# A change to a kernel

A Trainium2 kernel in raw Bass. Each change is traced through the code before it is run; then its result is given, and at the end why.

## The inputs

From the reference program:

~~~python
D_MODEL = 1024
BATCH = 1
SEQ = 512
DEPTH = 1
GRID_W = 64
CTX_LEN = 256
DN_HEADS = 4
DN_DK = 128
DN_DV = 128
DN_QK = DN_HEADS * DN_DK
DN_WIDTH = DN_HEADS * DN_DV
DN_CONV_DIM = 2 * DN_QK + DN_WIDTH
SHORT_CONV = 7
CHUNK = 64
CF_CH = 512
CF_K = 31
D_MIX = DN_WIDTH + CF_CH
OFF_Z = DN_CONV_DIM
OFF_BA = OFF_Z + DN_WIDTH
OFF_CF = OFF_BA + 4 * DN_HEADS
D_IN = OFF_CF + 2 * CF_CH
N_EXPERTS = 64
TOP_K = 6
N_GROUPS = 8
TOPK_GROUPS = 4
D_EXPERT = 256
D_SHARED = 256
ROUTED_SCALE = 2.5
MOE_BLOCK = 128
EPS = 1e-6
SSM_GROUP = 16
SSM_WIDTH = D_MODEL // 2
SSM_GROUPS = SSM_WIDTH // SSM_GROUP
SSM_STATE = 64
CONV_WIDTH = D_MODEL
CONV_K = 3
D_FF = 4 * D_MODEL
NORM_EPS = 1e-6
DT_MIN = 1e-3
DT_MAX = 1e-1
SPLIT_SIZES = (SSM_WIDTH, CONV_WIDTH, CONV_WIDTH, CONV_WIDTH, D_MODEL, D_MODEL)
IN_COLS = sum(SPLIT_SIZES)
SPLIT_POINTS = tuple(int(v) for v in np.cumsum(SPLIT_SIZES)[:-1])
_drawn_inputs = setup_inputs
def setup_inputs(seed=0):
    out = dict(first_inputs(seed))
    for name, value in second_inputs(seed + 1).items():
        if name != "x":
            out[name + "_2"] = value
    return out
def setup_inputs(seed=0):
    import zlib
    import numpy as np
    out = dict(_drawn_inputs(seed))
    spreads = {}
    factors = {'c_ctx': 3.91,
     'cf_ln_g': 2.912,
     'cf_ln_b': 3.62,
     'norm_mix_g_2': 3.038,
     'b_in_2': 3.031,
     'lam_re_2': 64.0,
     'lam_im_2': 38.272,
     'log_dt_2': 39.616,
     'ssm_b_re_2': 54.24,
     'ssm_b_im_2': 54.4,
     'ssm_c_re_2': 54.728,
     'ssm_c_im_2': 53.432,
     'conv_b_2': 24.565,
     'norm_mlp_g_2': 12.962,
     'norm_final_g_2': 8.083,
     'ssm_d_2': 8.0}
    for name, (base, spread) in spreads.items():
        noise = np.random.default_rng([zlib.crc32(name.encode()), seed]).standard_normal(out[name].shape)
        drawn = base * np.exp(spread * noise) if base else spread * noise
        out[name] = jnp.asarray(drawn.astype(out[name].dtype))
    for name, factor in factors.items():
        out[name] = (out[name] * factor).astype(out[name].dtype)
    return out
~~~

## The kernel

This version passes the check below. Parts that the changes do not touch are left out, as marked.

~~~python
import concourse.bass as bass
from concourse import mybir
from contextlib import ExitStack
F32 = mybir.dt.float32
U32 = mybir.dt.uint32
I32 = mybir.dt.int32
ALU = mybir.AluOpType
ACT = mybir.ActivationFunctionType
AX = mybir.AxisListType
P = 128
D = 1024
KD = D // P
T_X, T_C = 512, 256
# ... lines 14 to 28 left out
N_EXP, TOP_K, N_GRP, GRP, KEEP_GRP = 64, 6, 8, 8, 4
# ... lines 30 to 58 left out
def build(nc, a, out, h2d, yd):
    ctx = ExitStack()
    with ctx:
# ... lines 62 to 64 left out
        def S(name):
            if name not in sems:
                sems[name] = nc.alloc_semaphore(f"{PHASES[phase[0]]}_{name}")
            return sems[name]
        top = [0]
        def at(off, n):
            assert off + n <= 53184, (off, n)
            top[0] = max(top[0], off + n)
            return arena[:, off:off + n]
        bank = [ctx.enter_context(nc.psum_tensor(f"bank{i}", [P, 512], F32)) for i in range(8)]
        WCH = KD * 512
# ... lines 76 to 85 left out
        XR_AT = o
# ... lines 87 to 92 left out
        MR_AT = o
        o += 4 * D
        SZ_AT = o
# ... lines 96 to 102 left out
        ones = at(o, P); o += P
        upto = at(o, 2 * P).rearrange("p (d c) -> p d c", d=2); o += 2 * P
        lvlc = at(o, 2 * 2 * CHUNK).rearrange("p (d l c) -> p d l c", d=2, l=2)
        kdf = at(o + 256, 48).rearrange("p (d t h) -> p d t h", d=2, t=NT)
        dif = at(o + 304, SUB * SUB).rearrange("p (i j) -> p i j", i=SUB)
        pair = at(o + 768, 4 * CHUNK).rearrange("p (d w c) -> p d w c", d=2, w=2)
        negm = at(o + 1024, 2 * CHUNK).rearrange("p (d c) -> p d c", d=2)
        gcs_all = at(o + 1152, 48).rearrange("p (d t h) -> p d t h", d=2, t=NT)
        glx = at(o + 1200, 96).rearrange("p (c t d h) -> p c t d h", c=2, t=NT, d=2)
        eg_all = at(o + 1296, 48).rearrange("p (d t h) -> p d t h", d=2, t=NT)
        bge = at(o + 1344, 48).rearrange("p (d t h) -> p d t h", d=2, t=NT)
        swap = at(o + 1392, P)
# ... lines 115 to 121 stand in the diff
        R2 = [2 * WCH + 512 * i for i in range(8)]
        TA = [tmpA + 512 * i for i in range(12)]
        TE = [TB + 512 * i for i in range(11)]
        def blocks(*offs):
            return [at(off, 512) for off in offs]
        cbqd = blocks(TE[8], TE[9])
        ett1 = blocks(TE[2], TE[3])
        mm_ = blocks(TE[4], TE[5])
        kbg = blocks(TE[0], TE[1])
        MR = [MR_AT + 512 * i for i in range(8)]
        R1 = [WCH + 2048 + 512 * i for i in range(4)]
        itlt = {0: blocks(MR[0], MR[1]), 1: blocks(MR[2], MR[3]), 2: blocks(R1[0], R1[1]), 5: blocks(R1[2], R1[3]),
                3: blocks(R2[0], R2[1]), 4: blocks(R2[2], R2[3])}
        xy_homes = [blocks(TE[7], TE[10]), [o_acc[:, 2, :], o_acc[:, 3, :]], blocks(TA[9], TE[6]), blocks(MR[0], MR[1])]
        xy = [xy_homes[i] for i in (0, 1, 2, 0, 3, 2)]
        vb = [blocks(R2[4], R2[5]), blocks(TA[7], TA[8])]
        kd = [blocks(R2[6], R2[7]), blocks(TA[0], TA[1])]
        wT = blocks(TA[2], TA[3])
        qdT = [blocks(TA[4], TA[5]), blocks(TA[10], TA[11])]
# ... lines 141 to 163 left out
        cs = take(16).rearrange("p (k s) -> p k s", k=KD)
# ... lines 165 to 189 left out
        rst = at(MR[2], 512)
# ... lines 191 to 201 left out
        csp = at(TB + 4928, KD * 32).rearrange("p (k c) -> p k c", k=KD)
        parts = [at(TB + 3904 + 512 * i, 512) for i in range(2)]
# ... lines 204 to 208 left out
        rslot = [at(SZ_AT, WCH), at(XR_AT, WCH)]
# ... lines 210 to 216 left out
            return ap.to_broadcast(shape)
        MODC = [8, 12, 0, 4]
        LOADS = [("wmod", 2), ("wmod", 3), ("wmod", 0), ("wmod", 1)] + [("win", j) for j in (1, 2, 4, 5, 3)] + [("wout", 0)]
        SLOTS = [0, 2, 0, 2, 2, 0, 1, 2, 0, 0]
        NTH = [SLOTS[:n + 1].count(SLOTS[n]) for n in range(10)]
        NTH[6] = 2
        OF_WIN = 3
        WOUT = 9
        CBANK = [0, 5, 6, 7]
        PAIRS = [((0, p), (1, [1, 0, 5, 4, 3, 2][p])) for p in range(6)]
        MIX = [(0, 7), (6, 1), (2, 5), (4, 3)]
        TILES = [0, 1, 2, 5, 3, 4]
# ... lines 229 to 234 stand in the diff
        zeros = at(MR_AT, 1040)
        SQ = CHUNK * CHUNK + CHUNK
        SET = 8 * HEADS * SQ
        lt_d = [yd[64 + 130 * s:64 + 130 * s + 130, :].rearrange("r d -> (r d)") for s in range(3)]
        XY = CHUNK * 2 * CHUNK + CHUNK
        xy_d = [yd[454 + 260 * s:454 + 260 * s + 260, :].rearrange("r d -> (r d)") for s in range(3)]
        def lower_rows(t, d, c):
            s, i = PAIR_OF[t]
            z0 = ((2 * d + i) * 2 + c) * HEADS * SQ
            v = lt_d[s][z0:z0 + HEADS * SQ].rearrange("(h z) -> h z", h=HEADS)
            return v[:, 0:CHUNK * CHUNK].rearrange("h (i j) -> i h j", j=CHUNK)
        def diagonal(flat, z0, pitch):
            n = (pitch + 1) * SUB
            v = flat[z0:z0 + 64 * n].rearrange("(q z) -> q z", q=64)
            return v[:, 0:SUB * pitch].rearrange("q (i j) -> q i j", j=pitch)
        def lower_diagonal(s, d):
            return diagonal(lt_d[s], d * SET // 2, CHUNK)[:, :, 0:SUB]
        def inverse_diagonal(s, d, x):
            return diagonal(xy_d[s], d * 4 * HEADS * XY, 2 * CHUNK)[:, :, CHUNK * x:CHUNK * x + SUB]
        def inverse_rows(t, d, c):
            s, i = PAIR_OF[t]
# ... lines 256 to 262 stand in the diff
        def gate_bank(g):
            return bank[0] if g == 2 else bank[5 + g % 2]
        def tok(t):
            s = t * P if t < NT_C else PAD + t * P
            return slice(s, s + P)
        def end_phase():
            nc.all_engine_barrier()
            nc.clear_and_free_semaphores(list(sems.values()))
            nc.all_engine_barrier()
            sems.clear()
            phase[0] += 1
        with nc.Block() as block:
            @block.sync
            def _(sp):
                sp.dma_start(cs, a["cT"]).then_inc(S("c_in"), 16)
# ... lines 278 to 285 left out
                    if before:
                        sp.wait_ge(*spent(before[-1]))
                    elif SLOTS[n] == 1:
                        sp.wait_ge(S("qkv_mm"), 4)
                    name, j = LOADS[n]
                    sp.dma_start(ring[SLOTS[n]], a[name][j]).then_inc(S(f"w_in{SLOTS[n]}"), 16)
                def win0(half):
                    cs_ = slice(256 * half, 256 * half + 256)
                    sp.dma_start(ring[1].rearrange("p (k c) -> p k c", k=KD)[:, :, cs_],
                                 a["win"][0].rearrange("p (k c) -> p k c", k=KD)[:, :, cs_]).then_inc(S(("win0_in", "w_in1")[half]), 16)
                def rload(r):
                    if r == 1:
# ... lines 298 to 308 stand in the diff
                sp.dma_start(cols, a["cols"]).then_inc(S("cols_in"), 16)
                wload(1)
                win0(0)
                wload(2)
                wload(3)
                win0(1)
                sp.dma_start(x_raw[:, 0:NT_C, :], a["ctx"].rearrange("(t p) d -> p t d", p=P)).then_inc(S("ctx_in"), 16)
                sp.dma_start(rowb, a["rows"][0:16].partition_broadcast(P)).then_inc(S("row_in"), 16)
                sp.dma_start(mrb, a["b_mod_row"].rearrange("(p c) -> p c", c=32)).then_inc(S("mb_in"), 16)
                rload(0)
                wload(4)
                wload(5)
                rload(1)
                wload(6)
                sp.wait_ge(S("ident"), 1)
                for s in range(3):
                    for x in range(2):
                        sp.dma_start(xy_d[s][x * 130 * D:(x + 1) * 130 * D].rearrange("(p c) -> p c", p=P), zeros).then_inc(S("zero_out"), 16)
                for r in range(2, 8):
                    rload(r)
                    rstore(r - 2)
                wload(7)
                rstore(6)
# ... lines 332 to 338 stand in the diff
                sp.wait_ge(S("mrs_out"), 16)
                def lower_out(f):
                    t = TILES[f]
                    for d in range(2):
                        sp.wait_ge(S("lt"), 2 * f + d + 1)
                        for c in range(2):
                            sp.dma_start(lower_rows(t, d, c), hw(itlt[t][d])[rows64(c), :, 1, :]).then_inc(S("lt_out"), 16)
                def blocks_in(s):
                    if s >= 1:
                        sp.wait_ge(S("solved"), s)
                    sp.wait_ge(S("lt_out"), 16 * 8 * (s + 1))
                    for d in range(2):
# ... lines 351 to 417 left out
            def _(pe):
# ... lines 419 to 421 left out
                def quarters(b, w):
                    for step in range(2):
                        for j in range(4):
                            k = 2 * j + step
                            mm = pe.matmul(b[32 * j:32 * j + 32, :], csp[:, k, :], w[:, k, :], start=(step == 0), stop=(step == 1))
                    return mm
                def modcol_turned(n):
# ... lines 429 to 431 left out
                    for m in range(4):
                        mm = pe.transpose(bank[7][:, m * P:(m + 1) * P], parts[n % 2][:, m * P:(m + 1) * P], ident)
# ... lines 434 to 444 left out
                pe.wait_ge(S("cs"), 1)
                quarters(bank[5], arrived(0)).then_inc(S("modcol_mm"), 1)
# ... lines 447 to 451 left out
                quarters(bank[6], arrived(1)).then_inc(S("modcol_mm"), 1)
# ... lines 453 to 462 left out
                quarters(bank[6], w).then_inc(S("modcol_mm"), 1)
# ... lines 464 to 468 left out
                quarters(bank[6], w).then_inc(S("modcol_mm"), 1)
# ... lines 470 to 485 left out
                for m in range(2):
                    mm = pe.transpose(bank[7][:, m * P:(m + 1) * P], parts[0][:, m * P:(m + 1) * P], ident)
# ... lines 488 to 503 left out
                    pe.wait_ge(S("wbap"), 1)
                    for step in range(2):
                        for j in range(4):
                            k = 2 * j + step
                            pe.matmul(bank[0][32 * j:32 * j + 32, :], wbap[:, k, :], hT[:, k, T_C:], start=(step == 0), stop=(step == 1))
                    for step in range(2):
                        for j in range(4):
                            k = 2 * j + step
                            mm = pe.matmul(bank[7][32 * j:32 * j + 32, 0:T_C], wbap[:, k, :], hT[:, k, 0:T_C], start=(step == 0), stop=(step == 1))
                    mm.then_inc(S("bap_mm"), 1)
                def heads_in():
                    pe.wait_ge(S("ba_part"), 2)
                    for t in range(NT):
# ... lines 517 to 526 stand in the diff
                    bx, bcx = bank[3 - 2 * (m % 2)], bank[4 - 2 * (m % 2)]
                    if m >= 5:
                        pe.wait_ge(S("qkv_cp"), m - 1)
                    for k in range(KD):
                        lhs = w[:, k, (m % 4) * P:(m % 4 + 1) * P]
                        mm = pe.matmul(bx[:, 0:T_X], lhs, hT[:, k, T_C:], start=(k == 0), stop=(k == KD - 1))
                        if m == 4:
                            pe.wait_ge(S("hT_c"), k + 1)
                        mm = pe.matmul(bcx[:, 0:T_C], lhs, hT[:, k, 0:T_C], start=(k == 0), stop=(k == KD - 1))
                    mm.then_inc(S("qkv_mm"), 1)
                    if m == 4:
# ... lines 538 to 544 stand in the diff
                    if ks[0] == 0:
                        if g <= 1:
                            pe.wait_ge(S("mr_part"), 7 + g)
                        elif g == 2:
                            pe.wait_ge(S("ba"), 1)
                        elif g >= 10:
                            pe.wait_ge(S("z"), g - 9)
                        elif g % 2 == 1:
                            pe.wait_ge(S("cfs"), (g - 1) // 2)
                        else:
                            pe.wait_ge(S("yc"), 1 if g == 4 else g // 2)
                    for k in ks:
                        mm = pe.matmul(b[:, :], w[:, k, (g % 4) * P:(g % 4 + 1) * P], hT[:, k, T_C:],
# ... lines 558 to 588 left out
                def front(f):
# ... lines 590 to 593 left out
                    for d in range(2):
                        pe.wait_ge(S("cb"), 2 * f + d + 1)
                        for c in range(2):
                            r = rows64(c)
                            mm = pe.matmul(bank[3 + d][r, :], ones[r, 0:CHUNK], cbqd[d][r, :], start=True, stop=True)
# ... lines 599 to 614 left out
                def cumulated():
# ... lines 616 to 619 left out
                    for c in range(2):
                        pe.matmul(bank[4][:, 48 + 48 * c:96 + 48 * c], ones[rows64(c), :], gg[rows64(c), :, :, :], start=True,
# ... lines 622 to 751 left out
                for p in range(1, 6):
# ... lines 753 to 759 left out
                    if p == 1:
                        pe.wait_ge(S("cv_a"), 60)
                        pe.wait_ge(S("z"), 3)
                        for j in range(4):
                            mm = pe.matmul(bank[5][:, :], ones, cv[:, j, :], start=(j == 0), stop=(j == 3))
                        mm.then_inc(S("cf_sum"), 1)
                    if p == 2:
                        pe.wait_ge(S("cf_sq"), 4)
                        for j in range(4):
                            mm = pe.matmul(bank[5][:, :], ones, sq_cf[:, j, :], start=(j == 0), stop=(j == 3))
# ... lines 770 to 837 left out
            def _(act):
                act.wait_ge(S("c_in"), 16)
                act.wait_ge(S("consts"), 2)
                act.activation(csp[:, :, 0:2], cs, ACT.Silu).then_inc(S("cs"), 1)
                def square(out_, t):
                    act.activation(out_, x_raw[:, t, :], ACT.Square, accum_out=ss[:, t:t + 1]).then_inc(S("ss"), 1)
                def col_part(n):
# ... lines 845 to 847 left out
                    act.activation(parts[n % 2], bank[5 if n == 0 else 6][:, :], ACT.Copy).then_inc(S("part"), 1)
                def scaled(k):
                    act.wait_ge(S("xtp_mm"), k + 1)
                    act.activation(hT[:, k, T_C:], bank[1 + k % 4][:, :], ACT.Copy, scale=scg[:, k, 0:1]).then_inc(S("hT_a"), 1)
# ... lines 852 to 860 left out
                act.activation(rt[:, NT_C:NT], ss[:, NT_C:NT], ACT.Sqrt, scale=1.0 / D, bias=eps1).then_inc(S("rt"), 1)
# ... lines 862 to 881 left out
                act.activation(parts[0][:, 0:2 * P], bank[6][:, 0:2 * P], ACT.Copy).then_inc(S("qb_part"), 1)
                def context_norm():
                    act.wait_ge(S("ctx_in"), 16)
                    for t in range(NT_C):
                        square(junk_c[t], t)
                    act.wait_ge(S("ss"), NT)
                    act.activation(rt[:, 0:NT_C], ss[:, 0:NT_C], ACT.Sqrt, scale=1.0 / D, bias=eps1).then_inc(S("rt"), 1)
                def context_rows():
                    for k in range(KD):
                        act.wait_ge(S("ctp_mm"), k // 2 + 1)
                        act.activation(hT[:, k, 0:T_C], bank[CBANK[k // 2]][:, (k % 2) * T_C:(k % 2 + 1) * T_C], ACT.Identity,
                                       scale=scg[:, k, 1:2], bias=mc[:, k, 1:2]).then_inc(S("hT_c"), 1)
                def row_part(r):
                    act.wait_ge(S("modrow_mm"), r + 1)
                    if r == 0:
# ... lines 897 to 907 stand in the diff
                            act.wait_ge(S("conv"), m - 1)
                        px = padb[m % 2][:, 2 * PAD + T_C:2 * PAD + T_C + T_X]
                        if m == 0:
                            act.wait_ge(S("qb"), 1)
                        if m < 2:
                            ins = act.activation(px, bank[(0, 5)[m]][:, 0:T_X], ACT.Identity, bias=qb[:, m:m + 1])
                        elif m < 4:
                            ins = act.activation(px, bank[m - 1][:, 0:T_X], ACT.Copy)
                        else:
                            act.activation(px, bank[3 - 2 * (m % 2)][:, 0:T_X], ACT.Copy)
                            ins = act.activation(padb[m % 2][:, PAD:PAD + T_C], bank[4 - 2 * (m % 2)][:, 0:T_C], ACT.Copy)
                        ins.then_inc(S("qkv_cp"), 1)
                    if m == 1:
# ... lines 921 to 932 stand in the diff
                        act.activation(sz[:, g - 8, :], gate_bank(g)[:, :], ACT.Silu).then_inc(S("z"), 1)
                    elif g % 2 == 1:
                        act.wait_ge(S("zcf_mm"), g + 1)
                        if g >= 3:
                            act.wait_ge(S("yc"), (g - 1) // 2)
                        act.activation(sg_t, bank[6][:, :], ACT.Sigmoid).then_inc(S("cfs"), 1)
                def decayed(f):
                    for d in range(2):
                        act.wait_ge(S("dd"), 2 * f + d + 1)
                        if f >= 1:
                            act.wait_ge(S("lt"), 2 * f - 1 + d)
                        act.activation(hw(mm_[d])[:, :, 0, :], h4(ett1[d][:, 0:BLK]), ACT.Exp).then_inc(S("ex"), 1)
# ... lines 945 to 955 left out
                for i in range(NT):
# ... lines 957 to 963 left out
                    act.activation(vt[:, t, :], bank[2][:, :], ACT.Copy).then_inc(S("vt"), 1)
                    act.wait_ge(S("ssq"), i + 1)
                    act.activation(rq[:, 0:4], ssq[:, 0:4], ACT.Sqrt, bias=eps1).then_inc(S("rq"), 1)
                    act.activation(rq[:, 4:8], ssq[:, 4:8], ACT.Sqrt, scale=float(P), bias=epsP).then_inc(S("rq"), 1)
# ... lines 968 to 971 left out
                    ins = act.activation(qkvT[:, 4:8, tok(t)], h4(bank[3][:, :]), ACT.Copy)
                    if t >= NT_C:
                        ins = act.activation(qkvT[:, 0:4, tok(t)], h4(bank[4][:, :]), ACT.Copy)
# ... lines 975 to 981 left out
                def inner(n):
                    act.wait_ge(S("ws_mm"), n + 1)
                    act.activation(vn, bank[4][:, :], ACT.Copy).then_inc(S("vn"), 1)
                def out_copy(q, j):
                    act.wait_ge(S("o_mm"), 2 * (q - 2) + j + 1)
                    act.activation(o_acc[:, mix_of(q, j), :], bank[5][:, :], ACT.Copy).then_inc(S("o_ev"), 1)
                def queries(l, p):
# ... lines 989 to 991 left out
                    act.activation(qdT[p % 2][l], bank[1 + 2 * l][:, :], ACT.Copy).then_inc(S(f"qdT{l}"), 1)
                def level_t(l, p, n):
                    act.wait_ge(S(f"t1_mm{l}"), 2 * p + n + 1)
                    act.activation(ett1[l][:, BLK:], bank[2 * l][:, BLK:], ACT.Copy).then_inc(S(f"t1{l}"), 1)
                def scaled_keys(l, p):
# ... lines 997 to 1000 left out
                    for h in range(HEADS):
                        ins = act.activation(kbg[l][:, hd(h)], kn[:, t, hd(h)], ACT.Identity, scale=bge[:, d, t, h:h + 1])
                    ins.then_inc(S(f"kbg{l}"), 1)
                def scaled_values(l, p):
# ... lines 1005 to 1007 left out
                    for h in range(HEADS):
                        ins = act.activation(vb[p % 2][l][:, hd(h)], vt[:, t, hd(h)], ACT.Identity, scale=beta[:, t, d, h:h + 1])
                    ins.then_inc(S(f"vb{l}"), 1)
                def weights(l, p):
                    act.wait_ge(S(f"wT_mm{l}"), p + 1)
                    act.activation(wT[l][:, 0:BLK], bank[2 * l][:, 0:BLK], ACT.Copy)
                    act.activation(wT[l][:, BLK:], bank[1 + 2 * l][:, 0:BLK], ACT.Copy).then_inc(S(f"wT{l}"), 1)
                for p in range(6):
# ... lines 1016 to 1049 left out
                    if p == 2:
# ... lines 1051 to 1053 left out
                        act.activation(rst, bank[5][:, :], ACT.Sqrt, scale=1.0 / 512, bias=eps1).then_inc(S("cf_rt"), 1)
                    if p >= 4:
                        for l in range(2):
                            act.wait_ge(S(f"qd{l}"), 4)
                        for j in (2 * p - 8, 2 * p - 7):
                            act.wait_ge(S("cfn"), j + 1)
                            act.activation(heads[:, 4 + j, :], cen[:, j, :], ACT.Silu, scale=col("cf_g", j), bias=col("cf_lb", j)).then_inc(S("cfh"), 1)
# ... lines 1061 to 1063 left out
                def rooted(n, of):
                    act.wait_ge(S("ossq"), n)
                    act.activation(so[:, 4 * of.start:4 * of.stop], so[:, 4 * of.start:4 * of.stop], ACT.Sqrt, scale=1.0 / P, bias=eps1).then_inc(S("orq"), 1)
# ... lines 1067 to 1074 left out
                def turned_out(t, half):
                    act.wait_ge(S("h2T_mm"), 2 * t + half + 1)
                    act.activation(h2T[:, 4 * half:4 * half + 4, t * P:(t + 1) * P], bank[half][:, :].rearrange("p (k c) -> p k c", k=4),
                                   ACT.Copy).then_inc(S("h2T"), 1)
                for t in range(NT_X):
# ... lines 1080 to 1084 left out
                    act.activation(rt[:, t:t + 1], ss[:, t:t + 1], ACT.Sqrt, scale=1.0 / D, bias=eps1).then_inc(S("hrt"), 1)
# ... lines 1086 to 1092 left out
            def _(dve):
                count = {}
                def link(ins, signal="dve_chain"):
                    count[signal] = count.get(signal, 0) + 1
                    ins.then_inc(S(signal), 1)
                    dve.wait_ge(S(signal), count[signal])
# ... lines 1099 to 1101 left out
                dve.memset(csp, 0.0).then_inc(S("consts"), 1)
# ... lines 1103 to 1109 left out
                dve.tensor_reduce(pick16, ident.rearrange("p (j c) -> p c j", j=4)[:, 0:16, :], AX.X, ALU.add)
# ... lines 1111 to 1116 left out
                def modcol(n):
# ... lines 1118 to 1120 left out
                    dve.tensor_reduce(o4, v[:, :, 0:2, :], AX.X, ALU.add).then_inc(S("modcol_rd"), 1)
# ... lines 1122 to 1149 left out
                dve.tensor_reduce(qb.rearrange("p (m r) -> p m r", r=1), v[:, :, 0:1, :], AX.X, ALU.add).then_inc(S("qb"), 1)
# ... lines 1151 to 1175 left out
                def head_gates():
# ... lines 1177 to 1180 left out
                    for t in range(NT):
                        ins = dve.tensor_tensor(g1[:, t, :, :], ba[:, t, :, 1, :], db[:, 0, :, :], ALU.add)
# ... lines 1183 to 1186 left out
                for m in range(12):
# ... lines 1188 to 1200 left out
                    for i in range(1, CONV_K):
                        ins = dve.scalar_tensor_tensor(out=ac, in0=pd[:, lo + i:lo + i + n], scalar=col("conv_w", m * CONV_K + i),
# ... lines 1203 to 1229 left out
                def masked(f):
# ... lines 1231 to 1236 left out
                    for d in range(2):
                        dve.wait_ge(S("mb"), 2 * f + d + 1)
                        if t >= NT_C:
                            ins = dve.tensor_tensor(itlt[t][d], bank[7][:, :], mm_[d], ALU.mult)
                        else:
                            ins = dve.tensor_tensor(hw(itlt[t][d])[:, :, 1, :], hw(bank[7][:, :])[:, :, 1, :], hw(mm_[d])[:, :, 1, :], ALU.mult)
# ... lines 1243 to 1246 left out
                for t in range(NT):
                    ins = dve.scalar_tensor_tensor(out=gg[:, t, :, :], in0=g1[:, t, :, :], scalar=-1.0, in1=na[:, 0, :, :],
# ... lines 1249 to 1253 left out
                for c in range(2):
                    for d in range(2):
                        r = rows64(c)
                        ins = dve.tensor_tensor(kdf[r, d, :, :], glx[r, c, :, d, :], gcs_all[r, d, :, :], ALU.subtract)
                ins.then_inc(S("gcs"), 1)
                nsq = 0
                for i in range(NT):
# ... lines 1261 to 1263 left out
                    dve.tensor_reduce(ssq[:, 0:4], h4(sq_t[0]), AX.X, ALU.add)
                    if t >= NT_C:
                        nsq += 1
                        dve.wait_ge(S("sq"), nsq)
                        dve.tensor_reduce(ssq[:, 4:8], h4(sq_t[1]), AX.X, ALU.add).then_inc(S("ssq"), 1)
                    else:
                        dve.memset(ssq[:, 4:8], 1.0).then_inc(S("ssq"), 1)
                    if i >= 1:
                        decay(i - 1)
                    dve.wait_ge(S("rq"), 2 * (i + 1))
                    link(dve.reciprocal(rq2, rq))
                    r3 = rq2.rearrange("p (a h o) -> p a h o", a=2, o=1)
                    ins = dve.tensor_tensor(h4(kn[:, t, :]), h4(bank[1][:, :]), bc(r3[:, 0, :, :], [P, 4, P]), ALU.mult)
                    if t >= NT_C:
                        ins = dve.tensor_tensor(h4(qn[:, t - NT_C, :]), h4(bank[0][:, :]), bc(r3[:, 1, :, :], [P, 4, P]), ALU.mult)
                    ins.then_inc(S("kqn"), 1)
                    if i >= 1:
# ... lines 1281 to 1290 stand in the diff
                            ins = dve.scalar_tensor_tensor(out=bge[:, d, :, :], in0=beta[:, :, d, :], scalar=-1.0, in1=eg_all[:, d, :, :],
                                                           op0=ALU.mult, op1=ALU.mult)
                        ins.then_inc(S("bge"), 1)
                    if i >= 1:
                        for _ in range(5):
                            conv()
                    if i == 0:
                        gated(0)
                        gated(1)
                    elif i % 2 == 0:
                        gated(i // 2 + 1)
                decay(NT - 1)
                scaled_decay(NT - 1)
                masked(NT - 1)
                dve.memset(state.rearrange("p d c -> p (d c)"), 0.0)
                def carry(q, j):
# ... lines 1307 to 1311 left out
                    for l in range(2):
# ... lines 1313 to 1316 left out
                        for h in range(HEADS):
                            ins = dve.scalar_tensor_tensor(out=state[:, l, hd(h)], in0=state[:, l, hd(h)], scalar=glx[:, c, t, d, h:h + 1],
# ... lines 1319 to 1367 left out
                def summed(n, of):
                    dve.wait_ge(S("osq"), n)
                    dve.tensor_reduce(so[:, 4 * of.start:4 * of.stop], sq4[:, 512 * of.start:512 * of.stop].rearrange("p (g c) -> p g c", c=P), AX.X,
# ... lines 1371 to 1416 left out
            def _(pool):
                pool.memset(ident, 0.0)
                pool.memset(zeros, 0.0)
                pool.memset(ones, 1.0)
# ... lines 1421 to 1463 left out
                def chunks(f):
                    t = TILES[f]
                    for d in range(2):
                        if f >= 1:
                            pool.wait_ge(S("grow"), 2 * f - 1 + d)
                        for w in range(2):
                            v = h4(cbqd[d][:, w * BLK:(w + 1) * BLK])
                            ins = pool.tensor_tensor(v, bc(pair[:, d, w:w + 1, :], [P, 4, CHUNK]),
# ... lines 1472 to 1501 left out
                def chained(ins):
                    nm[0] += 1
                    ins.then_inc(S("mk"), 1)
                    pool.wait_ge(S("mk"), nm[0])
                def solve(s):
# ... lines 1507 to 1514 left out
                    else:
                        pool.wait_ge(S("qd1"), 1)
                    chained(pool.tensor_copy(upper[64:P], upper_in[64:P].rearrange("p i j -> p j i")))
                    chained(pool.tensor_copy(z, unit))
                    for k in range(SUB - 1, 0, -1):
                        n = SUB - k
                        chained(pool.tensor_tensor(dif[:, 0:k, 0:n], bc(upper[:, 0:k, k:k + 1], [P, k, n]), bc(z[:, k:k + 1, k:], [P, k, n]), ALU.mult))
                        chained(pool.tensor_tensor(z[:, 0:k, k:], z[:, 0:k, k:], dif[:, 0:k, 0:n], ALU.subtract))
                    pool.tensor_copy(zt, z.rearrange("p i j -> p j i")).then_inc(S("solved"), 1)
                def prepared(p):
                    for n in range(2):
                        for l in range(2):
# ... lines 1527 to 1532 stand in the diff
                pool.wait_ge(S("gg"), 1)
                pool.wait_ge(S("beta"), 1)
                for h in range(2):
                    pool.wait_ge(S(f"mr_out{h}"), 16 * 4)
                for f in range(4):
                    chunks(f)
                solve(0)
                chunks(4)
                chunks(5)
                prepared(0)
                solve(1)
                prepared(1)
# ... lines 1545 to 1609 left out
        c16 = {nm: tk(16) for nm in ("dt", "mag", "th", "r", "sn", "sh", "cs", "qre", "qim", "nqre", "nqim", "er", "ei", "den", "a", "b", "c", "d")}
# ... lines 1611 to 1636 left out
        def load_moe(sp):
# ... lines 1638 to 1681 left out
            for t in range(NT_X):
# ... lines 1683 to 1687 left out
                rows_t = yd[t * P * TOP_K:(t + 1) * P * TOP_K, :].rearrange("(p k) d -> p (k d)", k=TOP_K)
# ... lines 1689 to 1697 left out
        def moe_pe(pe):
# ... lines 1699 to 1710 left out
            for t in range(NT_X):
                for t2 in range(t):
                    pe.matmul(bank[4][:, t * N_EXP:(t + 1) * N_EXP], ones, ra[8][:, t2 * N_EXP:(t2 + 1) * N_EXP],
# ... lines 1714 to 1716 left out
            for t in range(NT_X):
                pe.matmul(bank[4][:, 256:256 + N_EXP], ones, ra[8][:, t * N_EXP:(t + 1) * N_EXP], start=(t == 0), stop=(t == 3))
            for t in range(NT_X):
                mm = pe.matmul(bank[4][0:N_EXP, 320:321], ra[8][:, t * N_EXP:(t + 1) * N_EXP], ones[:, 0:1], start=(t == 0), stop=(t == 3))
# ... lines 1721 to 1733 left out
            pe.matmul(bank[4][:, 0:NCOL], ones[0:N_EXP, :], expT[0:N_EXP, :], start=True, stop=True)
            pe.matmul(bank[4][:, NCOL:2 * NCOL], ones[0:N_EXP, :], offT[0:N_EXP, :], start=True, stop=True).then_inc(S("off_mm"), 1)
# ... lines 1736 to 1881 left out
        def moe_act(act):
            act.activation(ra[0], bank[3][:, 0:256], ACT.Tanh, scale=0.5).then_inc(S("th"), 1)
# ... lines 1884 to 1886 left out
            for c in range(3):
                act.wait_ge(S("tr_mm"), c + 1)
                act.activation(trT[c][0:N_EXP, :], bank[1 + c][0:N_EXP, :], ACT.Copy).then_inc(S("trc"), 1)
            def listed(n):
                w(act, "row_mm", n + 1)
                w(act, "ix_mm", n)
                act.activation(ixrow, bank[7][:, 0:P], ACT.Copy).then_inc(S("ixrow"), 1)
            def widen(n, h):
                for c in range(2):
                    w(act, "xt_mm", 2 * n + c + 1)
                    act.activation(xgT[h][:, 4 * c:4 * c + 4, :], bank[1 + c][:, :].rearrange("p (k c) -> p k c", k=4), ACT.Copy).then_inc(S("xgT"), 1)
# ... lines 1898 to 1912 left out
            act.activation(c16["sh"], c16["r"], ACT.Sin, scale=0.5, bias=zero1).then_inc(S("sin"), 1)
            def turned_out(t, c):
                act.wait_ge(S("xn1_mm"), 2 * t + c + 1)
                for k in range(4):
                    act.activation(tail_xnT[:, 4 * c + k, t * P:(t + 1) * P], bank[2 * t + c][:, k * P:(k + 1) * P], ACT.Copy, scale=col2("g2", 4 * c + k))
            act.wait_ge(S("scattered"), 1)
            for t in range(NT_X):
# ... lines 1920 to 1928 left out
                act.activation(xr[:, t, :], xs[:, t, :], ACT.Copy, scale=tail_rs[:, t, 0:1]).then_inc(S("tail_xr"), 1)
# ... lines 1930 to 1933 left out
        def moe_dve(dve):
            count = {}
            def link(ins, signal="dve_route"):
                count[signal] = count.get(signal, 0) + 1
                ins.then_inc(S(signal), 1)
                dve.wait_ge(S(signal), count[signal])
# ... lines 1940 to 1942 left out
            def choose(val, m8, k, seg, gt, eq, cnt, cum, n):
# ... lines 1944 to 1946 left out
                dve.tensor_reduce(cnt, v4(gt), AX.X, ALU.add)
# ... lines 1948 to 1977 left out
            dve.tensor_reduce(rsm[10][:, 0:4], v4(ra[10]), AX.X, ALU.add)
# ... lines 1979 to 1998 left out
            dve.tensor_reduce(ixsum, ident.rearrange("p (t c) -> p c t", t=4)[:, 0:8, :], AX.X, ALU.add)
# ... lines 2000 to 2024 left out
            dve.tensor_reduce(rank, tmp, AX.X, ALU.add)
            link(dve.tensor_tensor(excl, ov, less, ALU.mult))
            link(dve.tensor_reduce(exc, excl, AX.X, ALU.add))
# ... lines 2028 to 2030 left out
            link(dve.tensor_reduce(grp, tmp, AX.X, ALU.add))
# ... lines 2032 to 2034 left out
            link(dve.tensor_reduce(rsm[13][:, 8:9], rsm[13][:, 0:8], AX.X, ALU.add))
# ... lines 2036 to 2165 left out
            link(dve.tensor_tensor(c["cs"], c["sh"], c["sh"], ALU.mult))
            link(dve.tensor_scalar(c["cs"], c["cs"], -2.0, 1.0, ALU.mult, ALU.add))
            dve.tensor_copy(pw[0][0], c["cs"])
            dve.tensor_copy(pw[0][1], c["sn"])
            dve.tensor_tensor(c["ei"], c["mag"], c["sn"], ALU.mult)
            link(dve.tensor_tensor(c["er"], c["mag"], c["cs"], ALU.mult))
# ... lines 2172 to 2182 left out
            dve.tensor_tensor(lam[0], c["mag"], c["cs"], ALU.mult)
# ... lines 2184 to 2230 left out
        def moe_pool(pool):
# ... lines 2232 to 2254 left out
            def scatter(n, h):
# ... lines 2256 to 2258 left out
                pool.indirect_dma_start(yd, bass.IndirectOffsetOnAxis(ap=sidx[h], axis=0), yb[h], None,
# ... lines 2260 to 2380 left out
        with nc.Block() as block:
# ... lines 2382 to 2468 left out
            def _(pe):
# ... lines 2470 to 2576 left out
                for i in range(20):
# ... lines 2578 to 2584 left out
                    sums = (xnsum, xnsum, cvsum, zsum, zsum)[kind]
# ... lines 2586 to 2611 left out
                    block(b[2], s1, sums[0], True, False)
                    block(b[3], s3, sums[2], True, False)
# ... lines 2614 to 2618 left out
                    block(b[1], s2, sums[1], True, True)
# ... lines 2620 to 2622 left out
                    block(b[3], a22, sums[3], False, True)
# ... lines 2624 to 2780 left out
            def _(act):
# ... lines 2782 to 2789 left out
                def push_turned(q):
# ... lines 2791 to 2793 left out
                    act.activation(pushT[:, 0], bank[4][:, :].rearrange("p (s c) -> p s c", s=4), ACT.Copy)
                    act.activation(pushT[:, 1], bank[5][:, :].rearrange("p (s c) -> p s c", s=4), ACT.Copy).then_inc(S("pushT"), 1)
                def to_ends(q):
# ... lines 2797 to 2799 left out
                    for s in range(4):
                        ins = act.activation(ends[:, :, s, :], bank[4 + s][:, 0:2 * P].rearrange("p (r n) -> p r n", r=2), ACT.Copy)
                    ins.then_inc(S("ends"), 1)
                def lags(q):
# ... lines 2804 to 2807 left out
                    for s in range(4):
                        rows = slice(32 * s, 32 * s + 32)
                        ins = act.activation(lag[q % 2][rows, :, rows], bank[6][rows, 0:P].rearrange("p (m c) -> p m c", m=STEP), ACT.Copy)
# ... lines 2811 to 2815 left out
                for s in range(NS):
                    u = U0 + s
                    b0, b1, b2, b3 = tri_bank
                    if u % 3 == 2:
                        act.wait_ge(S("tv"), u // 3 + 1)
                        for j in (2 * (u // 3), 2 * (u // 3) + 1):
                            act.activation(cvT[:, j, :], cvp[j % 2][:, 2:514], ACT.Identity, scale=col2("conv_w2", 3 * j + 2),
# ... lines 2823 to 2826 left out
                    act.activation(t1s, b0, ACT.Copy).then_inc(S("t1s"), 1)
# ... lines 2828 to 2830 left out
                    act.activation(t5s, b2, ACT.Copy).then_inc(S("t5s"), 1)
# ... lines 2832 to 2853 left out
                for i in range(20):
# ... lines 2855 to 2861 left out
                    act.activation(j1s[i % 2], b[0][:, 0:HT], ACT.Copy).then_inc(S("j1s"), 1)
                    act.wait_ge(S("jm"), 7 * i + 2)
                    act.activation(j5s[i % 2], b[2][:, 0:HT], ACT.Copy).then_inc(S("j5s"), 1)
# ... lines 2865 to 2877 left out
                for s2 in range(2):
                    act.wait_ge(S("o_mm"), 2 * s2 + 1)
                    act.activation(o1s[s2], obank[s2][0][:, :], ACT.Copy).then_inc(S("o1s"), 1)
                for s2 in range(2):
                    act.wait_ge(S("o_mm"), 5 * (s2 + 1))
                    act.activation(o5s[s2], obank[s2][2][:, :], ACT.Copy).then_inc(S("o5s"), 1)
                    ta, tb = 2 * s2, 2 * s2 + 1
                    for i, (t, h, last) in enumerate(((ta, 0, False), (tb, 1, False), (ta, 1, True), (tb, 0, True))):
# ... lines 2886 to 2891 left out
                        if last:
                            act.wait_ge(S("c_ss"), n + 1)
                            act.wait_ge(S("c_pre"), t + 1)
                            act.activation(rtC[:, t:t + 1], ssC[:, 2 * t + h:2 * t + h + 1], ACT.Sqrt, scale=1.0 / D, bias=preC[:, t:t + 1]).then_inc(S("c_rt"), 1)
                for pr in range(16):
# ... lines 2897 to 2900 left out
                    act.activation(p1s[pr % 2], b[0][:, 0:HT], ACT.Copy).then_inc(S("p1s"), 1)
                    act.wait_ge(S("f1_mm"), 7 * pr + 2)
                    act.activation(p5s[pr % 2], b[2][:, 0:HT], ACT.Copy).then_inc(S("p5s"), 1)
                    act.wait_ge(S("f1_mm"), 7 * pr + 4)
                    act.activation(hidden[2 * pr][:, 0:HT], b[0][:, 0:HT], ACT.Copy).then_inc(S("c11"), 1)
                act.wait_ge(S("d_p5"), 1)
                act.wait_ge(S("dsum"), 64)
                for i in range(2):
                    act.activation(e5[i], bank[i][:, :], ACT.Copy).then_inc(S("e5"), 1)
                act.wait_ge(S("d_c"), 16)
                for i in range(2):
                    act.activation(e6[i], bank[4 + i][:, :], ACT.Copy).then_inc(S("e6"), 1)
                square = [0]
                def first_kept(u):
# ... lines 2915 to 2917 left out
                    act.activation(k1s[u % 2], deep_bank(u)[0], ACT.Copy).then_inc(S("k1s"), 1)
                def fifth_kept(u):
                    act.wait_ge(S("um"), 7 * u + 3)
                    act.activation(k5s[u % 2], deep_bank(u)[2], ACT.Copy).then_inc(S("k5s"), 1)
# ... lines 2922 to 2928 left out
                def root(t, n, ss):
                    act.wait_ge(S("e_ss"), ss)
                    act.wait_ge(S("e_pre"), n)
                    act.activation(rtE[:, t:t + 1], ssE[:, 2 * t + 1:2 * t + 2], ACT.Sqrt, scale=1.0 / D, bias=preE[:, t:t + 1]).then_inc(S("e_rt"), 1)
# ... lines 2933 to 2958 left out
            def _(dve):
                count = {}
                def link(ins, signal="dve_link"):
                    count[signal] = count.get(signal, 0) + 1
                    ins.then_inc(S(signal), 1)
                    dve.wait_ge(S(signal), count[signal])
# ... lines 2965 to 3035 left out
                def taps(js):
                    dve.wait_ge(S("tap"), js[-1] + 1)
                    for k in (1, 0):
                        for j in js:
                            ins = dve.scalar_tensor_tensor(out=cvT[:, j, :], in0=cvp[j % 2][:, k:k + 512], scalar=col2("conv_w2", 3 * j + k),
# ... lines 3041 to 3104 left out
                def block_sums(v, nk, sums, signal):
                    b11, b12, b21, b22 = v[:, 0:nk, lo], v[:, 0:nk, hi], v[:, nk:, lo], v[:, nk:, hi]
                    t1, t2, t3, t4 = sums
# ... lines 3108 to 3453 left out
                def to_all(i, j, term):
                    for v in range(2):
                        rows = xr[:, 2 * v + i, :].rearrange("p (h j c) -> p h j c", h=2, j=2)[:, :, j, :]
                        ins = dve.tensor_tensor(rows, rows, bc(term.rearrange("p (h c) -> p h c", h=1), [P, 2, 256]), ALU.add)
# ... lines 3458 to 3555 left out
def _layout(g):
# ... lines 3557 to 3602 left out
    blocks = np.zeros((P, 4, 16, 32), np.float32)
    for group in range(32):
        tile, s0, c0 = group // 2, group % 2 * 64, group % 2 * 16
        for m, (b, c) in enumerate((("ssm_b_re_2", "ssm_c_re_2"), ("ssm_b_im_2", "ssm_c_im_2"))):
            blocks[s0:s0 + 64, m, tile, c0:c0 + 16] = g[b][0, group]
            blocks[s0:s0 + 64, 2 + m, tile, c0:c0 + 16] = g[c][0, group].T
    a["ssmc"] = blocks.reshape(P, -1)
    return {name: np.ascontiguousarray(v) for name, v in a.items()}
def kernel(**inputs):
# ... lines 3612 to 3620 left out
    yd = nc.dram_tensor("expert_rows", (T_X * TOP_K, D), F32, kind="Internal").ap()
    build(nc, aps, out, h2d, yd)
    r = run_bass_kernel_spmd(nc, [{f"in_{name}": v for name, v in arrays.items()}], core_ids=[0])
    return r.results[0]["out"].reshape(1, T_X, D)
~~~

## The check

Each version is built for the chip and then run in the instruction-level simulator with its race detector on. The run must end, and the outputs must be finite and agree with the reference within bounds. A version can fail by a data race, a semaphore race, a deadlock, NaN or inf, wrong values, a read of memory that it has not written, or a refusal by the build. The simulator fills memory that was never written with NaN and refuses most reads of bytes that still belong to an earlier tile.

## Change 1, to the kernel above

~~~diff
--- before.py
+++ after.py
@@ -115,7 +115,7 @@
         o += 12 * P
         lvl = at(3 * WCH + KD * (T_C + T_X) + 10 * LC, 2 * 2 * P).rearrange("p (d l c) -> p d l c", d=2, l=2)
         small = at(o, 640); o += 640
-        mr4 = at(o, P).rearrange("p (j c) -> p j c", j=4); o += P
+        mr1 = at(o, 32); o += P
         mrs = small[:, 576:608]
         mrb = small[:, 608:640]
         TB = o
@@ -229,6 +229,7 @@
         PAIR_OF = {t: (i // 2, i % 2) for i, t in enumerate(TILES)}
         def sub(ap):
             return ap.rearrange("p (i j) -> p i j", i=SUB)
+        row_acc = blocks(MR[3], MR[4])
         upper, upper_in = [sub(at(MR[4] + 256 * i, 256)) for i in range(2)]
         inv = [[sub(at(MR[5 + b] + 256 * i, 256)) for i in range(2)] for b in range(2)]
         unit = sub(at(MR[7], 256))
@@ -256,7 +257,7 @@
             z0 = ((2 * d + i) * 2 + c) * HEADS * XY
             v = xy_d[s][z0:z0 + HEADS * XY].rearrange("(h z) -> h z", h=HEADS)
             return v[:, 0:CHUNK * 2 * CHUNK].rearrange("h (i j) -> i h j", j=2 * CHUNK)
-        mr_parts = yd[0:16, :].rearrange("(j r) d -> j (r d)", j=4)
+        mr_flat = yd[0:4, :].rearrange("r (j c) -> (r j) c", c=P)
         mr_row = yd[16:20, :].rearrange("r d -> (r d)")
         def mix_of(p, j):
             return 2 * (p - 2) + j if p < 4 else (3 - j if p == 4 else 1 - j)
@@ -298,11 +299,11 @@
                         sp.wait_ge(S("xtp_mm"), KD)
                         sp.wait_ge(S("ctp_mm"), 4)
                     if r >= 2:
-                        sp.wait_ge(S("modrow_mm"), r - 1)
+                        sp.wait_ge(S("row_acc"), r - 1)
                     sp.dma_start(rslot[r % 2], a["wmod"][4 + r]).then_inc(S(f"r_in{r % 2}"), 16)
                 def rstore(r):
                     sp.wait_ge(S("mr_part"), r + 1)
-                    sp.dma_start(mr_parts[:, r * 512:(r + 1) * 512], parts[r % 2][0:97:32, :]).then_inc(S(f"mr_out{r % 2}"), 16)
+                    sp.dma_start(mr_flat[r * 4:(r + 1) * 4, :], parts[r % 2][0:97:32, 0:P]).then_inc(S(f"mr_out{r % 2}"), 16)
                 for t in range(NT_X):
                     sp.dma_start(x_raw[:, NT_C + t, :], a["x"][t * P:(t + 1) * P, :]).then_inc(S(f"x_in{t}"), 16)
                 wload(0)
@@ -332,7 +333,7 @@
                 rstore(7)
                 for h in range(2):
                     sp.wait_ge(S(f"mr_out{h}"), 16 * 4)
-                sp.dma_start(mr4, mr_parts.rearrange("j (p c) -> p j c", c=32)).then_inc(S("mr4_in"), 16)
+                sp.dma_start(mr1, mr_flat.rearrange("j (q c) -> (j q) c", c=32)).then_inc(S("mr1_in"), 16)
                 wload(8)
                 sp.wait_ge(S("mr_sum"), 1)
                 sp.dma_start(mr_row.rearrange("(p c) -> p c", c=32), mrs).then_inc(S("mrs_out"), 16)
@@ -517,10 +518,12 @@
                         mm = pe.matmul(bank[0][:, t * 16:(t + 1) * 16], ba_part[:, t * P:(t + 1) * P], pick16, start=True, stop=True)
                     mm.then_inc(S("ba_mm"), 1)
                 def modrow_part(r):
-                    pe.wait_ge(S(f"r_in{r % 2}"), 16 * (r // 2 + 1))
+                    pe.wait_ge(S("row_acc"), r + 1)
                     if r >= 2:
                         pe.wait_ge(S("mr_part"), r - 1)
-                    quarters(bank[5 + r % 2], rslot[r % 2].rearrange("p (k c) -> p k c", k=KD)).then_inc(S("modrow_mm"), 1)
+                    for j in range(4):
+                        mm = pe.matmul(bank[5 + r % 2][32 * j:32 * j + 32, 0:P], ones[:, 0:32], row_acc[r % 2][:, j * P:(j + 1) * P], start=True, stop=True)
+                    mm.then_inc(S("modrow_mm"), 1)
                 for m in range(4, 12):
                     if m % 4 == 0:
                         w = arrived(OF_WIN + m // 4)
@@ -538,7 +541,9 @@
                         head_products()
                     if m == 5:
                         heads_in()
-                    modrow_part(m - 4)
+                    if m >= 5:
+                        modrow_part(m - 5)
+                modrow_part(7)
                 def gate_block(g, ks=range(KD)):
                     w = arrived(OF_WIN + 3 + g // 4)
                     b = gate_bank(g)
@@ -897,11 +902,17 @@
                         act.wait_ge(S("qb_tp"), 1)
                     if r >= 2:
                         act.wait_ge(S(f"mr_out{r % 2}"), 16 * (r // 2))
-                    act.activation(parts[r % 2], bank[5 + r % 2][:, :], ACT.Copy).then_inc(S("mr_part"), 1)
+                    act.activation(parts[r % 2][:, 0:P], bank[5 + r % 2][:, 0:P], ACT.Copy).then_inc(S("mr_part"), 1)
+                def row_scaled(r):
+                    act.wait_ge(S(f"r_in{r % 2}"), 16 * (r // 2 + 1))
+                    w = rslot[r % 2].rearrange("p (k c) -> p k c", k=KD)
+                    for k in range(KD):
+                        ins = act.activation(w[:, k, :], w[:, k, :], ACT.Copy, scale=csp[:, k, 0:1])
+                    ins.then_inc(S("row_sc"), 1)
                 act.wait_ge(S("padz"), 2)
-                for m in range(13):
-                    if m >= 5:
-                        row_part(m - 5)
+                for m in range(14):
+                    if m >= 6:
+                        row_part(m - 6)
                     if m < 12:
                         act.wait_ge(S("qkv_mm"), m + 1)
                         if m >= 2:
@@ -921,12 +932,14 @@
                         context_norm()
                     if m == 2:
                         context_rows()
-                    if m >= 1:
+                    if 1 <= m <= 12:
                         act.wait_ge(S("conv"), m)
                         if m - 1 == 10:
                             act.wait_ge(S("cmask"), 1)
                         js = tokX if m - 1 < 4 else slice(0, LC)
                         act.activation(qkvT[:, m - 1, js], acc[(m - 1) % 2][:, js], ACT.Silu).then_inc(S("qkv_silu"), 1)
+                    if 3 <= m <= 10:
+                        row_scaled(m - 3)
                 def gate_out(g):
                     if g >= 8:
                         act.wait_ge(S("zcf_mm"), g + 1)
@@ -1281,10 +1294,9 @@
                         scaled_decay(i - 1)
                         masked(i - 1)
                     if i == 0:
-                        dve.wait_ge(S("mr4_in"), 16)
+                        dve.wait_ge(S("mr1_in"), 16)
                         dve.wait_ge(S("mb_in"), 16)
-                        link(dve.tensor_reduce(mrs, mr4.rearrange("p j c -> p c j"), AX.X, ALU.add))
-                        dve.tensor_tensor(mrs, mrs, mrb, ALU.add).then_inc(S("mr_sum"), 1)
+                        dve.tensor_tensor(mrs, mr1, mrb, ALU.add).then_inc(S("mr_sum"), 1)
                     if i == 1:
                         dve.wait_ge(S("eg"), 1)
                         for d in range(2):
@@ -1527,6 +1539,16 @@
                             level(l, p, n)
                     for l in range(2):
                         keys(l, p)
+                def row_sums(r):
+                    pool.wait_ge(S("row_sc"), r + 1)
+                    if r >= 2:
+                        pool.wait_ge(S("modrow_mm"), r - 1)
+                    v = rslot[r % 2]
+                    chained(pool.tensor_tensor(v[:, 0:2048], v[:, 0:2048], v[:, 2048:4096], ALU.add))
+                    chained(pool.tensor_tensor(v[:, 0:1024], v[:, 0:1024], v[:, 1024:2048], ALU.add))
+                    pool.tensor_tensor(row_acc[r % 2], v[:, 0:512], v[:, 512:1024], ALU.add).then_inc(S("row_acc"), 1)
+                for r in range(8):
+                    row_sums(r)
                 chained(pool.memset(unit, 0.0))
                 chained(pool.affine_select(out=unit, in_=unit, compare_op=ALU.not_equal, fill=1.0, base=0, pattern=[[1, SUB], [-1, SUB]],
                                            channel_multiplier=0))
~~~

### Trace

1. Hunks, in order.
- `mr4` [128,4,32] becomes `mr1` [128,32] at the same offset.
- `row_acc = blocks(MR[3], MR[4])`: two [128,512] SBUF blocks.
- `mr_parts` becomes `mr_flat`: `yd[0:4]` seen as [32,128].
- `rload` r >= 2 waits `row_acc` instead of `modrow_mm`; `rstore` sends four rows of 128.
- The reload goes to `mr1`, semaphore `mr1_in`.
- `modrow_part`: ones matmuls on `row_acc`, banks 5/6; moved one `m` later, with a last call after the loop.
- ACT: `row_part` narrowed and moved to m-6; new `row_scaled` at m = 3..10; the loop reaches 13.
- DVE: one add instead of reduce and add.
- Pool: new `row_sums`, eight calls before `unit`.

2. Is the arithmetic the same? Before, column 0 of `csp[:, k, :]` multiplied `w[:, k, :]`; partitions 0, 32, 64, 96 held quarter sums and DVE added them. Now ACT does `w[:, k, :]` times `csp[:, k, 0:1]`. Pool adds 0:2048 to 2048:4096 (k 0..3 with 4..7), then 0:1024 to 1024:2048, then 0:512 to 512:1024: all eight k. The matmul with `ones[:, 0:32]` as stationary operand sums the 128 partitions, putting columns 128j..128j+127 on partitions 32j..32j+31. The same sum results.

3. Is the DRAM layout right? `mr_flat[r*4:(r+1)*4]` row 4r+j holds flat elements 512r+128j onward, and `parts[r % 2][0:97:32, 0:P]` is [4,128] in j order. The reload `"j (q c) -> (j q) c"` gives 32*4 = 128 partitions of 32, flat 32p+c, matching `mrb`'s `(p c)` with c=32 and the store to `mr_row`. `yd[0:4]` does not meet `yd[16:20]` or the rows from 64 on. SP waits for both `mr_out` at 64 (four stores each) before the reload, so read after write is closed.

4. Operands. ACT Copy with a [P,1] scale already appears in `scaled`. Pool touches only SBUF. Each matmul has K=128, M=32, N=128 in one bank, output at 0/32/64/96; every group is one matmul with `start=True`. Its clear covers the written quadrant only, per the Trainium skill's PSUM page, so the four groups are independent. All 128 partitions of columns 0:128 are written, so the copy `parts[r % 2][:, 0:P]` reads nothing unwritten.

5. Slot reuse: can SP overwrite `rslot` too soon? `rload(2)` waits `row_acc` 1, incremented by the third add of `row_sums(0)`. The two earlier adds are `chained`, and Pool waited `row_sc` 1, set by the eighth scaling on ACT, which is strict FIFO. So ACT and Pool are done with slot 0. Last: `rload(7)` waits `row_acc` 6, which is `row_sums(5)`, slot 1. Correct. `r_in0` can only go from 16 to 32 after ACT passed its wait at 16, so no foreign increments help.

6. `row_acc` reuse: `row_sums(2)` waits `modrow_mm` 1, the end of `modrow_part(0)`, before rewriting block 0; `row_sums(7)` waits 6, `modrow_part(5)`. PE waits `row_acc` r+1 before reading. Closed both ways.

7. Banks 5 and 6. `modrow_part(r)` for r >= 2 waits `mr_part` r-1, the copy of r-2 from the same bank. For r = 0, issued at the end of m = 5, earlier tenants include qkv block 1 (bank 5) and the context transposes through `CBANK` (5, 6, 7). PE waited `hT_c` up to 8 at m = 4 and `qkv_cp` 4 at m = 5, so both readers finished. Afterwards gate 0 waits `mr_part` 7 (`row_part(6)`, bank 5) and gate 1 waits 8 (bank 6). No collision.

8. Is there a cycle between ACT, Pool, PE and SP? First: ACT m=3 ends with `row_scaled(0)`, waiting `r_in0` 16. SP issues `rload(0)` after `wload(3)` and `win0(1)`, before anything that needs later ACT trips among printed waits. ACT m=4: `row_scaled(1)` needs `rload(1)`, behind `xtp_mm` and `ctp_mm` 4, which precede the `context_rows` of m=2. ACT m=5: `rload(2)` needs `qkv_mm` 4 (through `wload(6)`) and `row_acc` 1 from m=3's scaling.
Middle: ACT m=6 starts with `row_part(0)`, needing `modrow_mm` 1 from PE m=5, which needs `row_acc` 1. It raises `mr_part` 1, so SP passes `rstore(0)` and issues `rload(3)`, needing `row_acc` 2 (scaled at m=4). Then the `row_scaled(3)` at the end of m=6 can pass.
The margin is exact: `row_scaled(r)` at m=r+3 depends on `rstore(r-3)`, fed by `row_part(r-3)` at the start of that same trip. In trip order it closes.

9. Last trips. ACT m=10: `row_part(4)` needs PE m=9; then `rstore(4)`, `rload(7)`, `row_scaled(7)`. `rload(7)`'s `row_acc` 6 needs `row_sc` 6 (m=8) and `modrow_mm` 4 (PE m=8). PE m=10 needs `qkv_cp` 9, from ACT m=8, and `mr_part` 4, from ACT m=9. m=11, 12, 13 do `row_part(5)`, `(6)`, `(7)`; the `m < 12`, `1 <= m <= 12` and `3 <= m <= 10` guards keep the rest of trip 13 empty. `modrow_part(7)` follows the PE loop and needs `mr_part` 6 from ACT m=11, whose `qkv_mm` 12 precedes it on PE. SP's `rstore(5..7)` follow. `row_part(7)` waits `mr_out1` 48, stores 1, 3, 5. All counts meet; there are eight of each.

10. Does Pool now block a signal someone needs sooner? After `row_sums` come the `unit` set-up and then waits on `gg`, `beta` and `mr_out` at 64. Those already came after the whole row phase. The work in 1421–1463 stands before and is not shown.

11. Does `row_acc` clash with neighbours in MR? `zeros` ends at MR_AT+1040, below MR[3] at 1536. `itlt[1]` uses MR[2] and MR[3], written by `masked`, first called at i=1; DVE waited `mr1_in` at i=0, which follows every `mr_out` and hence every matmul. `upper`/`upper_in` lie in MR[4]: Pool's write follows `mr_out` 64, and SP's load follows its own waits on those. Earlier tenants of MR in the omitted lines are not visible; the first write to `row_acc` comes after ACT's m=3 scaling.

12. `csp` at TB+4928 overlaps `cbqd[1]` at TE[9] (TB+4608..5120). Its new last reader is ACT at m=10; `chunks` starts after `mr_out` 64, later than that. ACT reading its own Silu output needs an order: PE waited `cs` before the matmuls whose later signals (`qkv_mm`) ACT waits on, so it is ordered. `ones` comes from an early Pool memset; PE's wait on `row_acc` follows it on that queue and after several waited `mk` links.

13. `rslot[0]` lies on SZ, written as `sz` only after gate 8's `zcf_mm`, behind all modrow matmuls and so behind Pool's reads. The DVE add reads `mr1` and `mrb` after both DMA waits; the dropped `link` ordered the removed reduce before the add, and the add no longer reads that reduce's output.

14. Weighing: no fault follows from the printed lines. The riskiest new access is `row_acc[1]` in MR[4], shared with `upper`, closed by `pool.wait_ge(S(f"mr_out{h}"), 16 * 4)`. Next is the tight ACT–SP chain of step 8, closed by `row_part(m - 6)` preceding `row_scaled(m - 3)` in a trip. What remains is an unseen early tenant of MR. The forecast is a pass.

Verdict before the run: it passes the check (chance of passing: 85 in 100).

### Result

The version passed the check. It also gave the right result on a Trainium2 chip.

## Why change 1 passed

A near version was refused by the build:

~~~text
ValueError: I-4137: Engine Pool is invalid for TensorScalarPtr instruction. Must be DVE. A scalar_tensor_tensor runs only on the Vector engine (DVE), and the compiler refuses the program. Use nc.vector.scalar_tensor_tensor
  line 3639, in kernel: build(nc, aps, out, h2d, yd)
  line 1418, in build: @block.gpsimd
  line 1546, in _: row_sums(r)
  line 1541, in row_sums: ins = pool.scalar_tensor_tensor(out=sums, in0=w[:, k, :], scalar=csp[:, k, 0:1], in1=sums, op0=ALU.mult, op1=ALU.add)
~~~

From that version to this one (the hunks that bear on the fault; 5 others are left out):

~~~diff
--- before.py
+++ after.py
@@ -902,8 +904,14 @@
                         act.wait_ge(S(f"mr_out{r % 2}"), 16 * (r // 2))
                     act.activation(parts[r % 2][:, 0:P], bank[5 + r % 2][:, 0:P], ACT.Copy).then_inc(S("mr_part"), 1)
+                def row_scaled(r):
+                    act.wait_ge(S(f"r_in{r % 2}"), 16 * (r // 2 + 1))
+                    w = rslot[r % 2].rearrange("p (k c) -> p k c", k=KD)
+                    for k in range(KD):
+                        ins = act.activation(w[:, k, :], w[:, k, :], ACT.Copy, scale=csp[:, k, 0:1])
+                    ins.then_inc(S("row_sc"), 1)
                 act.wait_ge(S("padz"), 2)
-                for m in range(13):
-                    if m >= 5:
-                        row_part(m - 5)
+                for m in range(14):
+                    if m >= 6:
+                        row_part(m - 6)
                     if m < 12:
                         act.wait_ge(S("qkv_mm"), m + 1)
@@ -931,4 +939,6 @@
                         js = tokX if m - 1 < 4 else slice(0, LC)
                         act.activation(qkvT[:, m - 1, js], acc[(m - 1) % 2][:, js], ACT.Silu).then_inc(S("qkv_silu"), 1)
+                    if 3 <= m <= 10:
+                        row_scaled(m - 3)
                 def gate_out(g):
                     if g >= 8:
@@ -1531,16 +1541,11 @@
                         keys(l, p)
                 def row_sums(r):
-                    pool.wait_ge(S(f"r_in{r % 2}"), 16 * (r // 2 + 1))
-                    if r == 0:
-                        pool.wait_ge(S("cs"), 1)
+                    pool.wait_ge(S("row_sc"), r + 1)
                     if r >= 2:
                         pool.wait_ge(S("modrow_mm"), r - 1)
-                    w, sums = rslot[r % 2].rearrange("p (k c) -> p k c", k=KD), row_acc[r % 2]
-                    chained(pool.tensor_scalar(sums, w[:, 0, :], csp[:, 0, 0:1], None, ALU.mult))
-                    for k in range(1, KD):
-                        ins = pool.scalar_tensor_tensor(out=sums, in0=w[:, k, :], scalar=csp[:, k, 0:1], in1=sums, op0=ALU.mult, op1=ALU.add)
-                        if k < KD - 1:
-                            chained(ins)
-                    ins.then_inc(S("row_acc"), 1)
+                    v = rslot[r % 2]
+                    chained(pool.tensor_tensor(v[:, 0:2048], v[:, 0:2048], v[:, 2048:4096], ALU.add))
+                    chained(pool.tensor_tensor(v[:, 0:1024], v[:, 0:1024], v[:, 1024:2048], ALU.add))
+                    pool.tensor_tensor(row_acc[r % 2], v[:, 0:512], v[:, 512:1024], ALU.add).then_inc(S("row_acc"), 1)
                 for r in range(8):
                     row_sums(r)
~~~

The sum over the eight k blocks moves off TensorE. It could most easily have broken where the multiply by `csp[:, k, 0:1]` and the add are placed.

In the near version Pool did both in one instruction: `pool.scalar_tensor_tensor(out=sums, in0=w[:, k, :], scalar=csp[:, k, 0:1], in1=sums, op0=ALU.mult, op1=ALU.add)`. The build refused it: "Engine Pool is invalid for TensorScalarPtr instruction. Must be DVE." The deciding rule comes from that message.

Here ACT scales in place with `act.activation(w[:, k, :], w[:, k, :], ACT.Copy, scale=csp[:, k, 0:1])`. Pool keeps only `pool.tensor_tensor` adds on SBUF, a form that the passing `chunks` already issues on Pool.

The split adds a handover. `ins.then_inc(S("row_sc"), 1)` sits on the eighth scaling, and `pool.wait_ge(S("row_sc"), r + 1)` holds the adds. `chained` orders the first two adds before the next one.

It also makes ACT wait directly on SP's loads (`r_in`), in a loop that ACT's `row_part` already fed. `rload(r)` is issued after `rstore(r - 3)`, which needs `row_part(r - 3)`. ACT runs `row_part(m - 6)` at the start of trip m and `row_scaled(m - 3)` at its end, so for r = 3 both fall in trip 6 in the right order.

The trace in hindsight. Steps 8 and 9 carried the forecast: recounted, `rload(7)` needs `row_acc` 6, from `row_sc` 6 (ACT trip 8) and `modrow_mm` 4 (PE trip 8), and `row_part(7)` waits `mr_out1` at 48, three stores. Step 4 is thin where the near version failed: it says "Pool touches only SBUF" but does not ask whether Pool may issue the instruction; the accepted build settles that for `tensor_tensor`. Steps 10 and 11 left Pool's omitted earlier work and early tenants of MR open; the pass on these inputs shows no fault from either.

To carry over. When a multiply by a per-partition scalar and an add move to Pool, check that Pool may issue that instruction form: the build refuses `scalar_tensor_tensor` there. If the multiply goes to ACT instead, trace the new wait through the load and store loop trip by trip.
